# A change to a kernel

A Trainium2 kernel in Tile for eight cores. Each change is traced through the code before it is run; then its result is given, and at the end why.

## The inputs

From the reference program:

~~~python
D_MODEL = 1024
BATCH = 1
SEQ = 512
DEPTH = 2
CHUNK = 64
Q_BLOCK = 128
HEAD_DIM = 64
D_MIX = D_MODEL
A_HEADS = 6
A_LEFT_CHUNKS = 8
A_REL_MAX = 128
A_NUM_REL = CHUNK + A_REL_MAX
B_HEADS = 5
IDX_HEADS = 8
IDX_DIM = 32
TOPK_MAX = 256
C_HEADS = 5
C_Q_RANK = 384
C_KV_RANK = 256
C_NOPE = 64
C_ROPE = 32
C_V = 64
D_FF = 2816
ROPE_THETA = 10000.0
EPS = 1e-6
NEG = -1e30
A_W = A_HEADS * HEAD_DIM
B_W = B_HEADS * HEAD_DIM
C_W = C_HEADS * C_V
IN_SIZES = (A_W, A_W, A_W, B_W, B_W, B_W, IDX_HEADS * IDX_DIM, IDX_DIM, IDX_HEADS,
            C_Q_RANK, C_KV_RANK, C_ROPE)
D_IN = 3 * A_W + 3 * B_W + IDX_HEADS * IDX_DIM + IDX_DIM + IDX_HEADS + C_Q_RANK + C_KV_RANK + C_ROPE
kernel_name = "hybrid_streaming_chunkattn_dsa_mla_macaron"
_drawn_inputs = setup_float32
def setup_float32(seed: int = 0) -> dict:
    key = jax.random.key(0)
    ks = jax.random.split(key, 20)
    f32 = jnp.float32
    def nrm(k, shape, scale):
        return jax.random.normal(k, shape, f32) * scale
    def gain(k, n):
        return 1.0 + 0.02 * jax.random.normal(k, (DEPTH, n), f32)
    return {
        "x": jax.random.normal(ks[0], (BATCH, SEQ, D_MODEL), f32),
        "ffn1_norm": gain(ks[1], D_MODEL),
        "ffn1_w_gate": nrm(ks[2], (DEPTH, D_MODEL, D_FF), D_MODEL ** -0.5),
        "ffn1_w_up": nrm(ks[3], (DEPTH, D_MODEL, D_FF), D_MODEL ** -0.5),
        "ffn1_w_down": nrm(ks[4], (DEPTH, D_FF, D_MODEL), D_FF ** -0.5),
        "mix_norm": gain(ks[5], D_MODEL),
        "w_in": nrm(ks[6], (DEPTH, D_MODEL, D_IN), D_MODEL ** -0.5),
        "a_rel_bias": nrm(ks[7], (DEPTH, A_HEADS, A_NUM_REL), 0.1),
        "c_q_norm": gain(ks[8], C_Q_RANK),
        "c_kv_norm": gain(ks[9], C_KV_RANK),
        "c_w_uq": nrm(ks[10], (DEPTH, C_Q_RANK, C_HEADS * (C_NOPE + C_ROPE)), C_Q_RANK ** -0.5),
        "c_w_ukv": nrm(ks[11], (DEPTH, C_KV_RANK, C_HEADS * (C_NOPE + C_V)), C_KV_RANK ** -0.5),
        "w_out": nrm(ks[12], (DEPTH, D_MIX, D_MODEL), D_MIX ** -0.5),
        "ffn2_norm": gain(ks[13], D_MODEL),
        "ffn2_w_gate": nrm(ks[14], (DEPTH, D_MODEL, D_FF), D_MODEL ** -0.5),
        "ffn2_w_up": nrm(ks[15], (DEPTH, D_MODEL, D_FF), D_MODEL ** -0.5),
        "ffn2_w_down": nrm(ks[16], (DEPTH, D_FF, D_MODEL), D_FF ** -0.5),
        "final_norm": 1.0 + 0.02 * jax.random.normal(ks[17], (D_MODEL,), f32),
    }
def setup_float32(seed=0):
    import zlib
    import numpy as np
    out = dict(_drawn_inputs(seed))
    spreads = {}
    factors = {'ffn1_norm': 3.369,
     'mix_norm': 3.299,
     'a_rel_bias': 5.274,
     'c_q_norm': 8.0,
     'c_kv_norm': 8.0,
     'ffn2_norm': 4.291,
     'final_norm': 2.871}
    for name, (base, spread) in spreads.items():
        noise = np.random.default_rng([zlib.crc32(name.encode()), seed]).standard_normal(out[name].shape)
        drawn = base * np.exp(spread * noise) if base else spread * noise
        out[name] = __import__('jax').numpy.asarray(drawn.astype(out[name].dtype))
    for name, factor in factors.items():
        out[name] = (out[name] * factor).astype(out[name].dtype)
    return out
def setup_inputs():
    return {k: jnp.asarray(v).astype(jnp.bfloat16) for k, v in setup_float32(0).items()}
~~~

## The kernel

This version passes the check below.

~~~python
import numpy as np
import ml_dtypes
import concourse.bass as bass
from concourse import mybir
F16 = mybir.dt.float16
F32 = mybir.dt.float32
BF = mybir.dt.bfloat16
ACT = mybir.ActivationFunctionType
ALU = mybir.AluOpType
AX = mybir.AxisListType
PSUM = bass.MemoryType.PSUM
G8 = [list(range(8))]
ALL = ("core_a", "core_b", "hbm")
EPS = 1e-6
NSTEP = 19
def input_shard_spec():
    return {
        "x": (None, ALL, None),
        "ffn1_w_gate": (None, None, ALL),
        "ffn1_w_up": (None, None, ALL),
        "ffn1_w_down": (None, ALL, None),
        "ffn2_w_gate": (None, None, ALL),
        "ffn2_w_up": (None, None, ALL),
        "ffn2_w_down": (None, ALL, None),
    }
def _tables():
    bf = ml_dtypes.bfloat16
    t = {}
    pos = np.arange(512, dtype=np.float32)
    def rope_tab(d):
        inv = np.float32(10000.0) ** (-np.arange(0, d, 2, dtype=np.float32) / np.float32(d))
        ang = (pos[:, None] * inv[None, :]).astype(np.float32)
        rows = np.arange(128) % d % (d // 2)
        return np.cos(ang)[:, rows].T, np.sin(ang)[:, rows].T
    c64, s64 = rope_tab(64)
    c32, s32 = rope_tab(32)
    tab = np.stack([c64, s64, c32, s32], 1).astype(np.float32)
    t["rope"] = np.ascontiguousarray(tab.reshape(128, 4, 8, 64).transpose(2, 0, 1, 3))
    def rperm(d):
        m = np.zeros((128, 128), np.float32)
        h = d // 2
        for o in range(128):
            i = o % d
            if i < h:
                m[o + h, o] = -1.0
            else:
                m[o - h, o] = 1.0
        return m
    i64 = np.eye(64, dtype=np.float32)
    ii = np.concatenate([i64, i64], 0)
    t["cf"] = np.concatenate([rperm(64), rperm(32), ii, np.ones((128, 128), np.float32)], 1)
    jj = np.zeros((128, 128), np.float32)
    jj[:64, :64] = i64[::-1]
    jj[64:, 64:] = i64[::-1]
    two = np.zeros((128, 128), np.float32)
    two[:64, :64] = i64
    two[:64, 64:] = i64
    msel = np.zeros((128, 256), np.float32)
    msel[0, :] = 1.0
    msel[0, :64] = 0.0
    t["cb"] = np.concatenate([np.eye(128, dtype=np.float32), jj, two, np.ones((128, 128), np.float32), msel], 1).astype(bf)
    t["p2"] = np.ascontiguousarray(np.broadcast_to(2.0 ** -np.arange(1, NSTEP + 2), (64, NSTEP + 1))).astype(np.float32)
    t["ch"] = np.eye(128, dtype=np.float32).astype(np.float16)
    mask = np.where((np.arange(512) // 64)[None, :] <= np.arange(8)[:, None], 0.0, -1e30)
    t["mask"] = np.ascontiguousarray(np.broadcast_to(mask[:, None, :], (8, 128, 512))).astype(bf)
    m = np.zeros((8, 192, 576), np.float32)
    for r in range(8):
        tt = np.arange(576)
        rel = 64 * r + 63 - tt
        m[r, np.clip(rel, -63, 128) + 63, tt] = 1.0
    t["toep"] = np.ascontiguousarray(m.reshape(8, 2, 96, 576).transpose(0, 2, 1, 3)).astype(bf)
    return t
def kernel(tc, ins, outs):
    nc = tc.nc
    V, S, P, GP = nc.vector, nc.scalar, nc.tensor, nc.gpsimd
    tabs = {k: nc.inline_tensor(v, name="tab_" + k) for k, v in _tables().items()}
    from contextlib import ExitStack
    with ExitStack() as es:
        cpool = es.enter_context(tc.tile_pool(name="const", bufs=1))
        wpool = es.enter_context(tc.tile_pool(name="ffw", bufs=2))
        apool = es.enter_context(tc.tile_pool(name="atw", bufs=1))
        spool = es.enter_context(tc.tile_pool(name="sb", bufs=1))
        tpool = es.enter_context(tc.tile_pool(name="tmp", bufs=1))
        t2pool = es.enter_context(tc.tile_pool(name="tmp2", bufs=2))
        fpool = es.enter_context(tc.tile_pool(name="tmpf", bufs=5))
        ps = es.enter_context(tc.tile_pool(name="ps", bufs=6, space=PSUM))
        pm = es.enter_context(tc.tile_pool(name="pm", bufs=2, space=PSUM))
        def acc():
            return ps.tile([128, 512], F32, name="acc")
        def sm():
            return pm.tile([128, 512], F32, name="sm")
        pid = nc.sync.partition_id()
        xtok = spool.tile([64, 1024], BF, name="tok")
        nc.sync.dma_start(out=xtok[:], in_=ins["x"][0])
        cb = cpool.tile([128, 768], BF, name="cb")
        nc.sync.dma_start(out=cb[:], in_=tabs["cb"][:, :])
        idb, jjb, twob, oneb = (cb[:, i * 128:(i + 1) * 128] for i in range(4))
        msel = cb[:, 512:768]
        gst = cpool.tile([66, 128], BF, name="gst")
        goff = {}
        row = 0
        for nm in ("ffn1_norm", "mix_norm", "ffn2_norm", "c_q_norm", "c_kv_norm", "final_norm"):
            src = ins[nm]
            if nm == "final_norm":
                v = src[:].rearrange("(t p) -> t p", p=128)
            else:
                v = src[:, :].rearrange("l (t p) -> (l t) p", p=128)
            n = v.shape[0]
            nc.sync.dma_start(out=gst[row:row + n, :], in_=v)
            goff[nm] = (row, n // 2 if nm != "final_norm" else n)
            row += n
        cf = cpool.tile([128, 448], F32, name="cf")
        nc.sync.dma_start(out=cf[:], in_=tabs["cf"][:, :])
        r64, r32, ii2, onef = cf[:, 0:128], cf[:, 128:256], cf[:, 256:320], cf[:, 320:448]
        idh = cpool.tile([128, 128], F16, name="idh")
        nc.sync.dma_start(out=idh[:], in_=tabs["ch"][:, :])
        ffw, attw = {}, {}
        pend = []
        issued = []
        DEP = mybir.DependencyInfo(mybir.DependencyClass.Sync, mybir.DependencyReason.DATA)
        OUTST = 3
        def later(out, in_):
            pend.append((out, in_))
        def pump(n, after=None):
            for i in range(min(n, len(pend))):
                out, in_ = pend.pop(0)
                d = nc.sync.dma_start(out=out, in_=in_)
                if after is not None and i == 0:
                    tc.add_manual_dep(d.ins, after.ins.name, DEP, reason="prefetch window")
                if len(issued) >= OUTST:
                    tc.add_manual_dep(d.ins, issued[-OUTST].ins.name, DEP, reason="few prefetches in flight")
                issued.append(d)
        def plan_ffn(l, which):
            g = wpool.tile([128, 8, 352], BF, name="wg")
            u = wpool.tile([128, 8, 352], BF, name="wu")
            d = wpool.tile([128, 3, 1024], BF, name="wd")
            wg_, wu_ = ins[which + "_w_gate"], ins[which + "_w_up"]
            for h in range(2):
                for t, w_ in ((g, wg_), (u, wu_)):
                    later(t[:, h * 4:(h + 1) * 4, :], w_[l, h * 512:(h + 1) * 512].rearrange("(k p) f -> p k f", p=128))
            wdn = ins[which + "_w_down"][l]
            later(d[:, 0:2, :], wdn[0:256, :].rearrange("(k p) f -> p k f", p=128))
            later(d[0:96, 2, :], wdn[256:352, :])
            ffw[l, which] = (g, u, d)
        def plan_att(l):
            wt = apool.tile([128, 8, 3080], BF, name="win")
            for c0, c1 in ((1152, 3080), (0, 1152)):
                for k in range(8):
                    later(wt[:, k, c0:c1], ins["w_in"][l, k * 128:(k + 1) * 128, c0:c1])
            w = [wt[:, k, :] for k in range(8)]
            uq = apool.tile([128, 3, 480], BF, name="uq")
            ukv = apool.tile([128, 2, 640], BF, name="ukv")
            later(uq[:], ins["c_w_uq"][l].rearrange("(k p) f -> p k f", p=128))
            later(ukv[:], ins["c_w_ukv"][l].rearrange("(k p) f -> p k f", p=128))
            attw[l] = [w, wt, uq, ukv]
        def plan_wo(l):
            wo = apool.tile([128, 8, 1024], BF, name="wo")
            for t in range(0, 8, 2):
                later(wo[:, t:t + 2, :], ins["w_out"][l, t * 128:(t + 2) * 128].rearrange("(k p) f -> p k f", p=128))
            attw[l].append(wo)
        def repl_att(l):
            w, wt, uq, ukv = attw[l]
            wrep = apool.tile([128, 8, 2, 4, 32], BF, name="wrep")
            uqn = apool.tile([128, 3, 5, 64], BF, name="uqn")
            ukn = apool.tile([128, 2, 5, 64], BF, name="ukn")
            uqr = apool.tile([128, 3, 5, 4, 32], BF, name="uqr")
            for i, c in ((0, 2368), (1, 3048)):
                GP.tensor_copy(wrep[:, :, i, :, :], wt[:, :, c:c + 32].unsqueeze(2).to_broadcast([128, 8, 4, 32]))
            GP.tensor_copy(ukn[:], ukv[:].rearrange("p k (h c) -> p k h c", c=128)[:, :, :, 0:64])
            uqv = uq[:].rearrange("p k (h c) -> p k h c", c=96)
            GP.tensor_copy(uqn[:], uqv[:, :, :, 0:64])
            for k in range(3):
                GP.tensor_copy(uqr[:, k], uqv[:, k, :, 64:96].unsqueeze(2).to_broadcast([128, 5, 4, 32]))
            attw[l] = [w, wrep, uqn, uqr, ukn, ukv]
        plan_ffn(0, "ffn1")
        pump(6)
        ropet = cpool.tile([128, 4, 64], F32, name="ropet")
        nc.sync.dma_start(out=ropet[:], in_=tabs["rope"][bass.ds(pid, 1)].rearrange("o p a b -> (o p) a b"))
        maskt = cpool.tile([128, 512], BF, name="maskt")
        nc.sync.dma_start(out=maskt[:], in_=tabs["mask"][bass.ds(pid, 1)].rearrange("o p a -> (o p) a"))
        toep = fpool.tile([96, 2, 576], BF, name="f2k")
        nc.sync.dma_start(out=toep[:], in_=tabs["toep"][bass.ds(pid, 1)].rearrange("o p a b -> (o p) a b"))
        brow = cpool.tile([12, 192], BF, name="brow")
        nc.sync.dma_start(out=brow[:], in_=ins["a_rel_bias"][:, :, :].rearrange("l h r -> (l h) r"))
        gps = pm.tile([128, 66], BF, name="sm")
        P.transpose(gps[:], gst[:], idb[0:66, 0:66])
        gains = cpool.tile([128, 66], F32, name="gains")
        V.tensor_copy(gains[:], gps[:])
        def gain(nm, l):
            r0, n = goff[nm]
            return gains[:, r0 + l * n: r0 + (l + 1) * n]
        xps = pm.tile([128, 8, 64], BF, name="sm")
        for k in range(8):
            P.transpose(xps[:, k, :], xtok[:, k * 128:(k + 1) * 128], idb[0:64, 0:64])
        xT = spool.tile([128, 8, 64], F32, name="xT")
        V.tensor_copy(xT[:], xps[:])
        mhalf = cpool.tile([64, 1], F32, name="mhalf")
        GP.memset(mhalf[:], -0.5)
        p2 = cpool.tile([64, NSTEP + 1], F32, name="p2")
        nc.sync.dma_start(out=p2[:], in_=tabs["p2"][:, :])
        QD = cpool.tile([128, 2, 8, 128], F16, name="QD")
        GP.memset(QD[:], 0.0)
        QI = cpool.tile([128, 2, 8, 64], F16, name="QI")
        GP.memset(QI[:], 0.0)
        XB = cpool.tile([128, 6, 64], F32, name="XB")
        GP.memset(XB[:], 0.0)
        bps = pm.tile([96, 2, 12], BF, name="sm")
        for i in range(2):
            P.transpose(bps[:, i, :], brow[:, i * 96:(i + 1) * 96], idb[0:12, 0:12])
        bT = cpool.tile([96, 2, 12], BF, name="bT")
        V.tensor_copy(bT[:], bps[:])
        ev = fpool.tile([12, 576], BF, name="f2k")
        for c0, c1 in ((0, 288), (288, 576)):
            p_ = sm()
            for i in range(2):
                P.matmul(p_[0:12, 0:288], lhsT=bT[:, i, :], rhs=toep[:, i, c0:c1], start=(i == 0), stop=(i == 1))
            V.tensor_copy(ev[:, c0:c1], p_[0:12, 0:288])
        edr = nc.dram_tensor("edr", [12, 576], BF)
        nc.sync.dma_start(out=edr[:, :], in_=ev[:])
        bias = {}
        for l in range(2):
            bt = cpool.tile([128, 3, 512], BF, name=f"bias{l}")
            base = edr[:, :]
            for t in range(3):
                for g in range(2):
                    hrow = l * 6 + 2 * t + g
                    src = bass.AP(base.tensor, hrow * 576, [[1, 64], [1, 512]])
                    nc.sync.dma_start(out=bt[g * 64:(g + 1) * 64, t, :], in_=src)
            GP.tensor_tensor(bt[:], bt[:], maskt[:].unsqueeze(1).to_broadcast([128, 3, 512]), op=ALU.add)
            bias[l] = bt
        def exchange(*jobs):
            with tc.collective(replica_groups=G8, shared_outs=[j[0] for j in jobs], sems=len(jobs)) as cc:
                for (o, i, kw), sem in zip(jobs, cc.sems):
                    inc = cc.remote_dma_broadcast_einops(o, i, remote_sem=sem, **kw)
                    cc.wait_inc(sem, inc, acquire=[o])
        def norm(x, nt, gn, precise):
            D = nt * 128
            hn = max(1, nt // 2)
            sq = fpool.tile([128, nt, 64], F32, name="f2k")
            p_ = sm()
            for k0, k1 in ((0, hn), (hn, nt)):
                S.activation(sq[:, k0:k1, :], x[:, k0:k1, :], ACT.Square)
                for k in range(k0, k1):
                    P.matmul(p_[0:64, 0:1], lhsT=sq[:, k, :], rhs=onef[:, 0:1], start=(k == 0), stop=(k == nt - 1))
            xg = fpool.tile([128, nt, 64], F32, name="f2k")
            for k0, k1 in ((0, hn), (hn, nt)):
                V.tensor_tensor(xg[:, k0:k1, :], x[:, k0:k1, :], gn[:, k0:k1].unsqueeze(2).to_broadcast([128, k1 - k0, 64]), op=ALU.mult)
            v = tpool.tile([64, 1], F32, name="nv")
            V.tensor_scalar(v[:], p_[0:64, 0:1], 1.0 / D, EPS, op0=ALU.mult, op1=ALU.add)
            rs = tpool.tile([64, 1], F32, name="nrs")
            GP.tensor_tensor(rs[:], v[:], mhalf[:], op=ALU.pow)
            dr = tpool.tile([64, 64], F32, name="ndr")
            V.tensor_scalar(dr[:], ii2[0:64, :], rs[:], None, op0=ALU.mult)
            p2_ = sm()
            P.matmul(p2_[:, 0:64], lhsT=onef[0:64, :], rhs=dr[:], start=True, stop=True)
            hi = tpool.tile([128, nt, 64], F16, name=f"nhi{nt}")
            lo = tpool.tile([128, nt, 64], F16, name=f"nlo{nt}") if precise else None
            for k0, k1 in ((0, hn), (hn, nt)):
                rb = p2_[:, 0:64].unsqueeze(1).to_broadcast([128, k1 - k0, 64])
                if not precise:
                    V.tensor_tensor(hi[:, k0:k1, :], xg[:, k0:k1, :], rb, op=ALU.mult)
                    continue
                V.tensor_tensor(xg[:, k0:k1, :], xg[:, k0:k1, :], rb, op=ALU.mult)
                S.copy(hi[:, k0:k1, :], xg[:, k0:k1, :])
                V.tensor_tensor(lo[:, k0:k1, :], xg[:, k0:k1, :], hi[:, k0:k1, :], op=ALU.subtract)
            return hi, lo
        def ffn(l, which, precise, npre=0):
            wg, wu, wd = ffw[l, which]
            parts = norm(xT[:], 8, gain(which + "_norm", l), precise)
            parts = [p_ for p_ in parts if p_ is not None]
            HT = []
            jobs = []
            for i, p_ in enumerate(parts):
                big = spool.tile([128, 2, 8, 256], F16, name=f"b{i}")
                for h in range(2):
                    t = big[:, h]
                    HT.append(t)
                    jobs.append((t, p_[:, h * 4:(h + 1) * 4, :].rearrange("p a b -> p (a b)"), dict(repeat="R p c -> S p R c")))
            exchange(*jobs)
            np_ = len(parts)
            G = [acc() for _ in range(3)]
            U = [acc() for _ in range(3)]
            MS = (128, 128, 96)
            for i in range(np_):
                for h in range(2):
                    ht = HT[2 * i + h].rearrange("p r (k t) -> p r k t", k=4)
                    for f in range(3):
                        for w, o in ((wg, G[f]), (wu, U[f])):
                            for k in range(4):
                                mm1 = P.matmul(o[0:MS[f], :], lhsT=w[:, h * 4 + k, f * 128:f * 128 + MS[f]], rhs=ht[:, :, k, :],
                                         start=(i == 0 and h == 0 and k == 0), stop=(i == np_ - 1 and h == 1 and k == 3))
                                if npre:
                                    pump(npre, mm1)
                                    npre = 0
            acts = []
            for f in range(3):
                M = MS[f]
                th = fpool.tile([128, 512], F32, name="f2k")
                S.activation(th[0:M, :], G[f][0:M, :], ACT.Tanh, scale=0.5)
                a1 = fpool.tile([128, 512], F32, name="f2k")
                V.scalar_tensor_tensor(a1[0:M, :], th[0:M, :], 1.0, G[f][0:M, :], op0=ALU.add, op1=ALU.mult)
                hi = spool.tile([128, 512], F16, name=f"ah{f}")
                if precise:
                    a2 = fpool.tile([128, 512], F32, name="f2k")
                    V.tensor_tensor(a2[0:M, :], a1[0:M, :], U[f][0:M, :], op=ALU.mult)
                    S.copy(hi[0:M, :], a2[0:M, :])
                    lo = spool.tile([128, 512], F16, name=f"al{f}")
                    V.tensor_tensor(lo[0:M, :], a2[0:M, :], hi[0:M, :], op=ALU.subtract)
                    acts.append((hi, lo))
                else:
                    V.tensor_tensor(hi[0:M, :], a1[0:M, :], U[f][0:M, :], op=ALU.mult)
                    acts.append((hi,))
            yp = [spool.tile([128, 2, 8, 256], F16, name=f"b{2 + i}") for i in range(np_)]
            yr = [spool.tile([128, 2, 8, 256], F16, name=f"b{i}") for i in range(np_)]
            for dt in range(8):
                y = acc()
                n = 0
                for f in range(3):
                    for a in acts[f]:
                        P.matmul(y[:], lhsT=wd[0:MS[f], f, dt * 128:(dt + 1) * 128], rhs=a[0:MS[f], :],
                                 start=(n == 0), stop=(n == 3 * np_ - 1))
                        n += 1
                h, k = dt // 4, dt % 4
                yv = y[:].rearrange("p (r t) -> p r t", r=8)
                dst = yp[0][:, h, :, k * 64:(k + 1) * 64]
                if dt % 2 == 0 or precise:
                    S.copy(dst, yv)
                else:
                    V.tensor_copy(dst, yv)
                if precise:
                    V.tensor_tensor(yp[1][:, h, :, k * 64:(k + 1) * 64], yv, dst, op=ALU.subtract)
            jobs = []
            for h in range(2):
                for i in range(np_):
                    jobs.append((yr[i][:, h], yp[i][:, h], dict(rearrange="R p S c -> S p R c")))
            exchange(*jobs)
            for h in range(2):
                y = sm()
                n = 0
                for i in range(np_):
                    for r in range(8):
                        P.matmul(y[:, 0:256], lhsT=idh[:], rhs=yr[i][:, h, r, :], start=(n == 0), stop=(n == 8 * np_ - 1))
                        n += 1
                xv = xT[:, h * 4:(h + 1) * 4, :].rearrange("p a b -> p (a b)")
                V.scalar_tensor_tensor(xv, y[:, 0:256], 0.25, xv, op0=ALU.mult, op1=ALU.add)
        def attn(l, precise, npre):
            w, wrep, uqn, uqr, ukn, ukv = attw[l]
            hs = [p_ for p_ in norm(xT[:], 8, gain("mix_norm", l), precise) if p_ is not None]
            nh = len(hs)
            def proj(out, col):
                n = 0
                for p_ in hs:
                    for k in range(8):
                        P.matmul(out, lhsT=col(w[k]) if not isinstance(col, int) else wrep[:, k, col].rearrange("p a b -> p (a b)"), rhs=p_[:, k, :], start=(n == 0), stop=(n == 8 * nh - 1))
                        n += 1
            def cols(a, n=128):
                return lambda t: t[:, a:a + n]
            def rot(x, nt, rm, ci, precise_out):
                p_ = sm()
                for a in range(0, nt, 8):
                    b_ = min(nt, a + 8)
                    P.matmul(p_[:, a * 64:b_ * 64], lhsT=rm, rhs=x[:, a:b_, :], start=True, stop=True)
                t1 = fpool.tile([128, 8, 64], F32, name="f2k")
                cb_ = ropet[:, ci, :].unsqueeze(1).to_broadcast([128, nt, 64])
                sb_ = ropet[:, ci + 1, :].unsqueeze(1).to_broadcast([128, nt, 64])
                GP.tensor_tensor(t1[:, 0:nt, :], x, cb_, op=ALU.mult)
                t2 = fpool.tile([128, 8, 64], F32, name="f2k")
                V.tensor_tensor(t2[:, 0:nt, :], p_[:, 0:nt * 64].rearrange("p (a b) -> p a b", b=64), sb_, op=ALU.mult)
                return t1, t2
            pI = sm()
            proj(pI[:, 0:64], cols(2112))
            proj(pI[:, 64:128], cols(2240))
            proj(pI[:, 128:192], 0)
            proj(pI[:, 192:256], 1)
            xi = fpool.tile([128, 4, 64], F32, name="f2k")
            S.copy(xi[:], pI[:, 0:256].rearrange("p (a b) -> p a b", b=64))
            t1, t2 = rot(xi[:], 4, r32, 2, precise)
            ri = fpool.tile([128, 4, 64], F32, name="f2k")
            V.tensor_tensor(ri[:], t1[:, 0:4, :], t2[:, 0:4, :], op=ALU.add)
            rh = tpool.tile([128, 2, 4, 64], F16, name="rh")
            S.copy(rh[:, 0], ri[:])
            NI = 2 if precise else 1
            if precise:
                V.tensor_tensor(rh[:, 1], ri[:], rh[:, 0], op=ALU.subtract)
            ksrc = spool.tile([128, 3, 64], F16, name="ksrc")
            V.tensor_copy(ksrc[:, 0:NI, :], rh[:, 0:NI, 2, :])
            V.tensor_copy(ksrc[:, 2, :], rh[:, 0, 3, :])
            if precise:
                V.tensor_copy(ksrc[64:96, 2, :], rh[64:96, 1, 3, :])
            for j in range(4):
                sl = slice(32 * j, 32 * j + 32)
                for q_ in range(NI):
                    (V if q_ else GP).tensor_copy(QI[sl, q_, j::4, :], rh[sl, q_, 0:2, :])
            KX = spool.tile([128, 3072], F16, name="b2")
            KI = KX[:, 0:1536].rearrange("p (r a b) -> p r a b", r=8, a=3)
            KR = KI[:, :, 2, :]
            KL = KX[:, 1536:3072].rearrange("p (r b) -> p r b", r=8)
            if not precise:
                V.tensor_copy(ksrc[:, 1, :], rh[:, 0, 2, :])
            exchange((KX[:, 0:1536].rearrange("p (r b) -> p r b", r=8), ksrc[:].rearrange("p a b -> p (a b)"), dict(repeat="R p c -> S p R c")))
            pw = sm()
            for g in range(2):
                n = 0
                for p_ in hs:
                    for k in range(8):
                        P.matmul(pw[64 * g:64 * g + 64, 0:8], lhsT=p_[:, k, :], rhs=w[k][:, 2400:2408],
                                 start=(n == 0), stop=(n == 8 * nh - 1))
                        n += 1
            iw = tpool.tile([128, 4], F32, name="iw")
            V.tensor_copy(iw[0:64, :], pw[0:64, 0:8:2])
            V.tensor_copy(iw[64:128, :], pw[64:128, 1:8:2])
            Dw = tpool.tile([128, 4, 64], F32, name="Dw")
            for p4 in range(4):
                V.tensor_scalar(Dw[:, p4, :], ii2, iw[:, p4:p4 + 1], None, op0=ALU.mult)
            kts = spool.tile([128, 8, 64], F16, name="kts")
            pA = sm()
            for i in range(6):
                proj(pA[:, i * 64:(i + 1) * 64], cols(i * 128))
            pAv = pA[:, 0:384].rearrange("p (a b) -> p a b", b=64)
            S.copy(kts[:, 0:3, :], pAv[:, 3:6, :])
            for g in range(2):
                sl = slice(64 * g, 64 * g + 64)
                S.activation(QD[sl, 0, 0:3, 64 * g:64 * g + 64], pAv[sl, 0:3, :], ACT.Copy, scale=0.125)
            vs = spool.tile([64, 1024], F16, name="tok")
            for c0, wc, n_ in ((0, 768, 384), (384, 1792, 320)):
                pv = sm()
                for k in range(8):
                    P.matmul(pv[0:64, 0:n_], lhsT=hs[0][:, k, :], rhs=w[k][:, wc:wc + n_], start=(k == 0), stop=(k == 7))
                S.copy(vs[:, c0:c0 + n_], pv[0:64, 0:n_])
            KT = spool.tile([128, 4096], F16, name="b1")
            KTa = KT[:, 0:1536].rearrange("p (r b) -> p r b", r=8)
            KTb = KT[:, 1536:4096].rearrange("p (r b) -> p r b", r=8)
            KTav = KTa.rearrange("p r (t k) -> p r t k", k=64)
            KTbv = KTb.rearrange("p r (t k) -> p r t k", k=64)
            VT = spool.tile([128, 4, 1024], F16, name="b0")
            exchange((KTa, kts[:, 0:3, :].rearrange("p a b -> p (a b)"), dict(repeat="R p c -> S p R c")),
                     (VT[:, :, 0:704], vs[:, 0:704], dict(repeat="R (a b) c -> S (R a) b c", sizes=dict(a=16, b=4))))
            pS = acc()
            for p4 in range(4):
                pd = acc()
                terms = [(0, 0), (1, 0), (0, 1)] if precise else [(0, 0)]
                for n, (qa, ka) in enumerate(terms):
                    P.matmul(pd[:], lhsT=QI[:, qa, 2 * p4:2 * p4 + 2, :], rhs=KI[:, :, ka, :], start=(n == 0), stop=(n == len(terms) - 1))
                rlu = fpool.tile([128, 512], F32, name="f2k")
                S.activation(rlu[:], pd[:], ACT.Relu)
                P.matmul(pS[0:64, :], lhsT=Dw[:, p4, :], rhs=rlu[:], start=(p4 == 0), stop=(p4 == 3))
            sS = tpool.tile([64, 512], F32, name="sS")
            rmx = tpool.tile([64, 1], F32, name="rmx")
            rmn = tpool.tile([64, 1], F32, name="rmn")
            V.tensor_reduce(rmx[:], pS[0:64, :], axis=AX.X, op=ALU.max)
            V.tensor_reduce(rmn[:], pS[0:64, :], axis=AX.X, op=ALU.min)
            V.tensor_tensor(sS[:], pS[0:64, :], maskt[0:64, :], op=ALU.add)
            rng = tpool.tile([64, 1], F32, name="rng")
            V.tensor_tensor(rng[:], rmx[:], rmn[:], op=ALU.subtract)
            steps = tpool.tile([64, NSTEP + 1], F32, name="steps")
            V.tensor_scalar(steps[:], p2[:], rng[:], None, op0=ALU.mult)
            thr = tpool.tile([64, NSTEP + 1], F32, name="thr")
            junk = tpool.tile([64, 512], BF, name="junk")
            cnt = tpool.tile([64, 1], F32, name="cnt")
            ge = tpool.tile([64, 1], F32, name="ge")
            V.tensor_tensor(thr[:, 0:1], rmn[:], steps[:, 0:1], op=ALU.add)
            for i in range(NSTEP):
                c_ = thr[:, i:i + 1]
                V.tensor_scalar(junk[:], sS[:], c_, 0.0, op0=ALU.is_ge, op1=ALU.add, accum_out=cnt[:])
                last = i == NSTEP - 1
                V.tensor_scalar(ge[:], cnt[:], 127.5, steps[:, i:i + 1], op0=ALU.is_ge, op1=ALU.mult)
                V.scalar_tensor_tensor(thr[:, i + 1:i + 2], ge[:], c_, steps[:, i:i + 1] if last else steps[:, i + 1:i + 2],
                                       op0=ALU.add, op1=ALU.subtract)
            mB = tpool.tile([64, 512], BF, name="mB")
            V.tensor_scalar(mB[:], sS[:], thr[:, NSTEP:NSTEP + 1], -1e30, op0=ALU.is_lt, op1=ALU.mult)
            pC = sm()
            for i in range(2):
                proj(pC[:, i * 64:(i + 1) * 64], cols(2792 + i * 128))
            for i in range(3):
                proj(pC[:, (2 + i) * 64:(3 + i) * 64], cols(2408 + i * 128))
            xc = tpool.tile([128, 5, 64], F32, name="xc")
            S.copy(xc[:], pC[:, 0:320].rearrange("p (a b) -> p a b", b=64))
            ckv = [p_ for p_ in norm(xc[:, 0:2, :], 2, gain("c_kv_norm", l), precise) if p_ is not None]
            cq = [p_ for p_ in norm(xc[:, 2:5, :], 3, gain("c_q_norm", l), precise) if p_ is not None]
            pB = sm()
            for i, (a, n_) in enumerate(((1152, 128), (1280, 128), (1408, 64), (1472, 128), (1600, 128), (1728, 64))):
                proj(pB[0:n_, i * 64:(i + 1) * 64], cols(a, n_))
            pBv = pB[:, 0:384].rearrange("p (a b) -> p a b", b=64)
            S.activation(XB[:, 0:2, :], pBv[:, 0:2, :], ACT.Copy, scale=0.125)
            S.activation(XB[0:64, 2, :], pBv[0:64, 2, :], ACT.Copy, scale=0.125)
            S.copy(XB[:, 3:5, :], pBv[:, 3:5, :])
            S.copy(XB[0:64, 5, :], pBv[0:64, 5, :])
            t1, t2 = rot(XB[:], 6, r64, 0, False)
            for g in range(2):
                sl = slice(64 * g, 64 * g + 64)
                nt = 3 if g == 0 else 2
                V.tensor_tensor(QD[sl, 0, 3:3 + nt, 64 * g:64 * g + 64], t1[sl, 0:nt, :], t2[sl, 0:nt, :], op=ALU.add)
                V.tensor_tensor(kts[sl, 3:3 + nt, :], t1[sl, 3:3 + nt, :], t2[sl, 3:3 + nt, :], op=ALU.add)
            pK = sm()
            def cproj(out, nk, col, parts):
                n = 0
                for p_ in parts:
                    for k in range(nk):
                        P.matmul(out, lhsT=col(k), rhs=p_[:, k, :], start=(n == 0), stop=(n == len(parts) * nk - 1))
                        n += 1
            def hd(wt, h0, n_):
                return lambda k: wt[:, k, h0:h0 + n_, :].rearrange("p h c -> p (h c)")
            cproj(pK[64:128, 0:64], 2, hd(ukn, 0, 1), ckv)
            cproj(pK[:, 64:128], 2, hd(ukn, 1, 2), ckv)
            cproj(pK[:, 128:192], 2, hd(ukn, 3, 2), ckv)
            pKv = pK[:, 0:192].rearrange("p (a b) -> p a b", b=64)
            S.copy(kts[64:128, 5, :], pKv[64:128, 0, :])
            S.copy(kts[:, 6:8, :], pKv[:, 1:3, :])
            if precise:
                klo = spool.tile([128, 3, 64], F16, name="klo")
                GP.memset(klo[0:64, 0, :], 0.0)
                V.tensor_tensor(klo[64:128, 0, :], pKv[64:128, 0, :], kts[64:128, 5, :], op=ALU.subtract)
                V.tensor_tensor(klo[:, 1:3, :], pKv[:, 1:3, :], kts[:, 6:8, :], op=ALU.subtract)
            pv = sm()
            for k in range(2):
                P.matmul(pv[0:64, 0:320], lhsT=ckv[0][:, k, :],
                         rhs=ukv[:, k, :].rearrange("p (h c) -> p h c", c=128)[:, :, 64:128], start=(k == 0), stop=(k == 1))
            vc = spool.tile([64, 320], F16, name="vc")
            S.copy(vc[:], pv[0:64, 0:320])
            jobs = [(KTb, kts[:, 3:8, :].rearrange("p a b -> p (a b)"), dict(repeat="R p c -> S p R c"))]
            if precise:
                jobs.append((KL, klo[:].rearrange("p a b -> p (a b)"), dict(repeat="R p c -> S p R c")))
                KLv = KL.rearrange("p r (t k) -> p r t k", k=64)
            jobs.append((VT[:, :, 704:1024], vc[:], dict(repeat="R (a b) c -> S (R a) b c", sizes=dict(a=16, b=4))))
            exchange(*jobs)
            sc = 96.0 ** -0.5
            pQ = sm()
            cproj(pQ[64:128, 0:64], 3, hd(uqn, 0, 1), cq)
            cproj(pQ[:, 64:128], 3, hd(uqn, 1, 2), cq)
            cproj(pQ[:, 128:192], 3, hd(uqn, 3, 2), cq)
            for g in range(2):
                sl = slice(64 * g, 64 * g + 64)
                t0 = 0 if g == 1 else 1
                src = pQ[sl, t0 * 64:192].rearrange("p (a b) -> p a b", b=64)
                dst = QD[sl, 0, 5 + t0:8, 64 * g:64 * g + 64]
                if precise:
                    qf = fpool.tile([128, 3, 64], F32, name="f2k")
                    S.activation(qf[sl, t0:3, :], src, ACT.Copy, scale=sc)
                    GP.tensor_copy(dst, qf[sl, t0:3, :])
                    GP.tensor_tensor(QD[sl, 1, 5 + t0:8, 64 * g:64 * g + 64], qf[sl, t0:3, :], dst, op=ALU.subtract)
                else:
                    S.activation(dst, src, ACT.Copy, scale=sc)
            pR = sm()
            for h in range(5):
                cproj(pR[:, h * 64:(h + 1) * 64], 3,
                      (lambda h_: lambda k: uqr[:, k, h_].rearrange("p a b -> p (a b)"))(h), cq)
            xr = fpool.tile([128, 5, 64], F32, name="f2k")
            S.activation(xr[:], pR[:, 0:320].rearrange("p (a b) -> p a b", b=64), ACT.Copy, scale=sc)
            t1, t2 = rot(xr[:], 5, r32, 2, precise)
            qr = spool.tile([128, 6, 64], F16, name="qr")
            GP.memset(qr[:, 0, :], 0.0)
            V.tensor_tensor(qr[:, 1:6, :], t1[:, 0:5, :], t2[:, 0:5, :], op=ALU.add)
            KRR = 32
            if precise:
                rr = fpool.tile([128, 5, 64], F32, name="f2k")
                V.tensor_tensor(rr[32:64], t1[32:64, 0:5, :], t2[32:64, 0:5, :], op=ALU.add)
                V.tensor_tensor(qr[32:64, 1:6, :], rr[32:64], qr[32:64, 1:6, :], op=ALU.subtract)
                KRR = 96
            oT = spool.tile([128, 8, 64], F16, name="oT")
            for t in (0, 1, 2, 6, 7, 3, 4, 5):
                s_ = acc()
                mm = []
                if t < 3:
                    mm.append((jjb, bias[l][:, t, :]))
                kt = KTav[:, :, t, :] if t < 3 else KTbv[:, :, t - 3, :]
                mm.append((QD[:, 0, t, :], kt))
                if precise and t >= 5:
                    mm.append((QD[:, 1, t, :], kt))
                    mm.append((QD[:, 0, t, :], KLv[:, :, t - 5, :]))
                if t >= 5:
                    mm.append((qr[0:KRR, 2 * t - 10:2 * t - 8, :], KR[0:KRR, :, :]))
                    mm.append((msel[0:1, 0:128] if t == 5 else msel[0:1, 128:256], maskt[0:1, :]))
                if t in (3, 4):
                    mm.append((twob[0:64, :], mB[:]))
                if t == 5:
                    mm.append((idb[0:64, :], mB[:]))
                for n, (a, b_) in enumerate(mm):
                    mi = P.matmul(s_[:], lhsT=a, rhs=b_, start=(n == 0), stop=(n == len(mm) - 1))
                if t == 6:
                    plan_wo(l)
                    wo = attw[l][-1]
                    plan_ffn(l, "ffn2")
                    pump(10, mi)
                nmx = t2pool.tile([128, 1], F32, name="nmx")
                V.tensor_reduce(nmx[:], s_[:], axis=AX.X, op=ALU.max, negate=True)
                pr = t2pool.tile([128, 512], F16, name="pr")
                den = t2pool.tile([128, 1], F32, name="den")
                S.activation(pr[:], s_[:], ACT.Exp, bias=nmx[:], accum_out=den[:])
                rd = t2pool.tile([128, 1], F32, name="rd")
                V.reciprocal(rd[:], den[:])
                dg = t2pool.tile([128, 128], F16, name="dg")
                V.tensor_scalar(dg[:], idh[:], rd[:], None, op0=ALU.mult)
                pt = acc()
                for b_ in range(4):
                    P.matmul(pt[:, b_ * 128:(b_ + 1) * 128], lhsT=pr[:, b_::4], rhs=dg[:], start=True, stop=True)
                pts = t2pool.tile([128, 4, 128], F16, name="pts")
                S.copy(pts[:], pt[:].rearrange("p (a b) -> p a b", b=128))
                po = sm()
                for g in range(2):
                    for b_ in range(4):
                        P.matmul(po[64 * g:64 * g + 64, 0:64], lhsT=VT[:, b_, (2 * t + g) * 64:(2 * t + g + 1) * 64],
                                 rhs=pts[:, b_, 64 * g:64 * g + 64], start=(b_ == 0), stop=(b_ == 3))
                S.copy(oT[:, t, :], po[:, 0:64])
            pO = acc()
            for dt in range(8):
                for t in range(8):
                    P.matmul(pO[:, dt * 64:(dt + 1) * 64], lhsT=wo[:, t, dt * 128:(dt + 1) * 128], rhs=oT[:, t, :],
                             start=(t == 0), stop=(t == 7))
            V.tensor_tensor(xT[:], xT[:], pO[:].rearrange("p (a b) -> p a b", b=64), op=ALU.add)
        plan_att(0)
        ffn(0, "ffn1", True, 18)
        repl_att(0)
        attn(0, True, 0)
        plan_ffn(1, "ffn1")
        plan_att(1)
        ffn(0, "ffn2", False, 12)
        ffn(1, "ffn1", False, 18)
        repl_att(1)
        attn(1, False, 0)
        ffn(1, "ffn2", False)
        yh, _ = norm(xT[:], 8, gain("final_norm", 0), False)
        yt = pm.tile([64, 8, 128], F16, name="sm")
        for k in range(8):
            P.transpose(yt[:, k, :], yh[:, k, :], idh[:])
        yo = spool.tile([64, 1024], BF, name="tok")
        V.tensor_copy(yo[:], yt[:].rearrange("p a b -> p (a b)"))
        YO = spool.tile([128, 4, 1024], BF, name="b3")
        exchange((YO[:], yo[:], dict(repeat="R (a b) c -> S (R a) b c", sizes=dict(a=16, b=4))))
        nc.sync.dma_start(out=outs[0][0].rearrange("(p b) c -> p b c", b=4), in_=YO[:])
~~~

## The check

Each version is built for the chip and then run in the instruction-level simulator with its race detector on. The run must end, and the outputs must be finite and agree with the reference within bounds. A version can fail by a data race, a semaphore race, a deadlock, NaN or inf, wrong values, a read of memory that it has not written, or a refusal by the build. The simulator fills memory that was never written with NaN and refuses most reads of bytes that still belong to an earlier tile. Tile gives a tile its slot at its first write; tiles of one tag take their slots in the order in which the code first writes them, while other ready work may be reordered; a deadlock over slots is found when the kernel is built. The race detector takes semaphore waits and drains, with what follows from them, as order. Queue order serves between TensorE's matmuls and transposes, except in the row-tile case below; on another engine it does not order a compute instruction's write after an earlier compute instruction's read, whatever the distance. It also counts as data races, when nothing orders them, two engines on one PSUM bank and 32-partition quadrant, reads included; two matmuls from different row tiles of one tiling mode into one bank and quadrant; and two Pool instructions in which different Q7 cores both read or both write the same 16 partitions, the cores being counted from each operand's start partition. A wait on an engine's compute instruction covers its earlier compute instructions. Most reads of SBUF or PSUM bytes last written under another tensor's name are refused, padding included.

## Change 1, to the kernel above

~~~diff
--- before.py
+++ after.py
@@ -81,6 +81,7 @@
         apool = es.enter_context(tc.tile_pool(name="atw", bufs=1))
         spool = es.enter_context(tc.tile_pool(name="sb", bufs=1))
         tpool = es.enter_context(tc.tile_pool(name="tmp", bufs=1))
+        t3pool = es.enter_context(tc.tile_pool(name="tmp3", bufs=3))
         t2pool = es.enter_context(tc.tile_pool(name="tmp2", bufs=2))
         fpool = es.enter_context(tc.tile_pool(name="tmpf", bufs=5))
         ps = es.enter_context(tc.tile_pool(name="ps", bufs=6, space=PSUM))
@@ -125,7 +126,7 @@
             for i in range(min(n, len(pend))):
                 out, in_ = pend.pop(0)
                 d = nc.sync.dma_start(out=out, in_=in_)
-                if after is not None and i == 0:
+                if after is not None:
                     tc.add_manual_dep(d.ins, after.ins.name, DEP, reason="prefetch window")
                 if len(issued) >= OUTST:
                     tc.add_manual_dep(d.ins, issued[-OUTST].ins.name, DEP, reason="few prefetches in flight")
@@ -204,30 +205,32 @@
         GP.memset(QI[:], 0.0)
         XB = cpool.tile([128, 6, 64], F32, name="XB")
         GP.memset(XB[:], 0.0)
-        bps = pm.tile([96, 2, 12], BF, name="sm")
-        for i in range(2):
-            P.transpose(bps[:, i, :], brow[:, i * 96:(i + 1) * 96], idb[0:12, 0:12])
-        bT = cpool.tile([96, 2, 12], BF, name="bT")
-        V.tensor_copy(bT[:], bps[:])
-        ev = fpool.tile([12, 576], BF, name="f2k")
-        for c0, c1 in ((0, 288), (288, 576)):
-            p_ = sm()
+        def build_bias():
+            bps = pm.tile([96, 2, 12], BF, name="sm")
             for i in range(2):
-                P.matmul(p_[0:12, 0:288], lhsT=bT[:, i, :], rhs=toep[:, i, c0:c1], start=(i == 0), stop=(i == 1))
-            V.tensor_copy(ev[:, c0:c1], p_[0:12, 0:288])
-        edr = nc.dram_tensor("edr", [12, 576], BF)
-        nc.sync.dma_start(out=edr[:, :], in_=ev[:])
-        bias = {}
-        for l in range(2):
-            bt = cpool.tile([128, 3, 512], BF, name=f"bias{l}")
-            base = edr[:, :]
-            for t in range(3):
-                for g in range(2):
-                    hrow = l * 6 + 2 * t + g
-                    src = bass.AP(base.tensor, hrow * 576, [[1, 64], [1, 512]])
-                    nc.sync.dma_start(out=bt[g * 64:(g + 1) * 64, t, :], in_=src)
-            GP.tensor_tensor(bt[:], bt[:], maskt[:].unsqueeze(1).to_broadcast([128, 3, 512]), op=ALU.add)
-            bias[l] = bt
+                P.transpose(bps[:, i, :], brow[:, i * 96:(i + 1) * 96], idb[0:12, 0:12])
+            bT = cpool.tile([96, 2, 12], BF, name="bT")
+            V.tensor_copy(bT[:], bps[:])
+            ev = fpool.tile([12, 576], BF, name="f2k")
+            for c0, c1 in ((0, 288), (288, 576)):
+                p_ = sm()
+                for i in range(2):
+                    P.matmul(p_[0:12, 0:288], lhsT=bT[:, i, :], rhs=toep[:, i, c0:c1], start=(i == 0), stop=(i == 1))
+                V.tensor_copy(ev[:, c0:c1], p_[0:12, 0:288])
+            edr = nc.dram_tensor("edr", [12, 576], BF)
+            nc.sync.dma_start(out=edr[:, :], in_=ev[:])
+            bias = {}
+            for l in range(2):
+                bt = cpool.tile([128, 3, 512], BF, name=f"bias{l}")
+                base = edr[:, :]
+                for t in range(3):
+                    for g in range(2):
+                        hrow = l * 6 + 2 * t + g
+                        src = bass.AP(base.tensor, hrow * 576, [[1, 64], [1, 512]])
+                        nc.sync.dma_start(out=bt[g * 64:(g + 1) * 64, t, :], in_=src)
+                GP.tensor_tensor(bt[:], bt[:], maskt[:].unsqueeze(1).to_broadcast([128, 3, 512]), op=ALU.add)
+                bias[l] = bt
+            return bias
         def exchange(*jobs):
             with tc.collective(replica_groups=G8, shared_outs=[j[0] for j in jobs], sems=len(jobs)) as cc:
                 for (o, i, kw), sem in zip(jobs, cc.sems):
@@ -421,6 +424,49 @@
             for g in range(2):
                 sl = slice(64 * g, 64 * g + 64)
                 S.activation(QD[sl, 0, 0:3, 64 * g:64 * g + 64], pAv[sl, 0:3, :], ACT.Copy, scale=0.125)
+            pS = acc()
+            pds = []
+            terms = [(0, 0), (1, 0), (0, 1)] if precise else [(0, 0)]
+            for p4 in range(4):
+                pd = acc()
+                for n, (qa, ka) in enumerate(terms):
+                    P.matmul(pd[:], lhsT=QI[:, qa, 2 * p4:2 * p4 + 2, :], rhs=KI[:, :, ka, :], start=(n == 0), stop=(n == len(terms) - 1))
+                pds.append(pd)
+            for p4 in range(4):
+                rlu = fpool.tile([128, 512], F32, name="f2k")
+                S.activation(rlu[:], pds[p4][:], ACT.Relu)
+                P.matmul(pS[0:64, :], lhsT=Dw[:, p4, :], rhs=rlu[:], start=(p4 == 0), stop=(p4 == 3))
+            sS = tpool.tile([64, 512], F32, name="sS")
+            rmx = tpool.tile([64, 1], F32, name="rmx")
+            lo_ = tpool.tile([64, NSTEP + 1], F32, name="lo_")
+            b_ = tpool.tile([64, NSTEP + 1], F32, name="b_")
+            g_ = tpool.tile([64, NSTEP + 1], F32, name="g_")
+            V.tensor_reduce(rmx[:], pS[0:64, :], axis=AX.X, op=ALU.max)
+            V.tensor_reduce(lo_[:, 0:1], pS[0:64, :], axis=AX.X, op=ALU.min)
+            V.tensor_tensor(sS[:], pS[0:64, :], maskt[0:64, :], op=ALU.add)
+            rng = tpool.tile([64, 1], F32, name="rng")
+            V.tensor_tensor(rng[:], rmx[:], lo_[:, 0:1], op=ALU.subtract)
+            st = tpool.tile([64, NSTEP + 1], F32, name="steps")
+            V.tensor_scalar(st[:], p2[:], rng[:], None, op0=ALU.mult)
+            junk = tpool.tile([64, 512], BF, name="junk")
+            cnt = tpool.tile([64, NSTEP], F32, name="cnt")
+            def col(t, i):
+                return t[:, i:i + 1]
+            for i in range(NSTEP):
+                base, off = (col(lo_, 0), col(st, 0)) if i == 0 else (col(b_, i), col(g_, i - 1))
+                V.scalar_tensor_tensor(junk[:], sS[:], base, off.to_broadcast([64, 512]), op0=ALU.subtract, op1=ALU.is_ge,
+                                       accum_out=col(cnt, i))
+                if i + 1 < NSTEP:
+                    if i == 0:
+                        GP.tensor_scalar(col(b_, 1), col(lo_, 0), col(st, 1), None, op0=ALU.add)
+                    else:
+                        GP.tensor_scalar(col(b_, i + 1), col(lo_, i - 1), col(g_, i - 1), col(st, i + 1), op0=ALU.add, op1=ALU.add)
+                if i > 0:
+                    GP.tensor_scalar(col(lo_, i), col(lo_, i - 1), col(g_, i - 1), None, op0=ALU.add)
+                V.tensor_scalar(col(g_, i), col(cnt, i), 127.5, col(st, i), op0=ALU.is_ge, op1=ALU.mult)
+            V.tensor_tensor(col(lo_, NSTEP), col(lo_, NSTEP - 1), col(g_, NSTEP - 1), op=ALU.add)
+            mB = tpool.tile([64, 512], BF, name="mB")
+            V.tensor_scalar(mB[:], sS[:], col(lo_, NSTEP), -1e30, op0=ALU.is_lt, op1=ALU.mult)
             vs = spool.tile([64, 1024], F16, name="tok")
             for c0, wc, n_ in ((0, 768, 384), (384, 1792, 320)):
                 pv = sm()
@@ -435,39 +481,6 @@
             VT = spool.tile([128, 4, 1024], F16, name="b0")
             exchange((KTa, kts[:, 0:3, :].rearrange("p a b -> p (a b)"), dict(repeat="R p c -> S p R c")),
                      (VT[:, :, 0:704], vs[:, 0:704], dict(repeat="R (a b) c -> S (R a) b c", sizes=dict(a=16, b=4))))
-            pS = acc()
-            for p4 in range(4):
-                pd = acc()
-                terms = [(0, 0), (1, 0), (0, 1)] if precise else [(0, 0)]
-                for n, (qa, ka) in enumerate(terms):
-                    P.matmul(pd[:], lhsT=QI[:, qa, 2 * p4:2 * p4 + 2, :], rhs=KI[:, :, ka, :], start=(n == 0), stop=(n == len(terms) - 1))
-                rlu = fpool.tile([128, 512], F32, name="f2k")
-                S.activation(rlu[:], pd[:], ACT.Relu)
-                P.matmul(pS[0:64, :], lhsT=Dw[:, p4, :], rhs=rlu[:], start=(p4 == 0), stop=(p4 == 3))
-            sS = tpool.tile([64, 512], F32, name="sS")
-            rmx = tpool.tile([64, 1], F32, name="rmx")
-            rmn = tpool.tile([64, 1], F32, name="rmn")
-            V.tensor_reduce(rmx[:], pS[0:64, :], axis=AX.X, op=ALU.max)
-            V.tensor_reduce(rmn[:], pS[0:64, :], axis=AX.X, op=ALU.min)
-            V.tensor_tensor(sS[:], pS[0:64, :], maskt[0:64, :], op=ALU.add)
-            rng = tpool.tile([64, 1], F32, name="rng")
-            V.tensor_tensor(rng[:], rmx[:], rmn[:], op=ALU.subtract)
-            steps = tpool.tile([64, NSTEP + 1], F32, name="steps")
-            V.tensor_scalar(steps[:], p2[:], rng[:], None, op0=ALU.mult)
-            thr = tpool.tile([64, NSTEP + 1], F32, name="thr")
-            junk = tpool.tile([64, 512], BF, name="junk")
-            cnt = tpool.tile([64, 1], F32, name="cnt")
-            ge = tpool.tile([64, 1], F32, name="ge")
-            V.tensor_tensor(thr[:, 0:1], rmn[:], steps[:, 0:1], op=ALU.add)
-            for i in range(NSTEP):
-                c_ = thr[:, i:i + 1]
-                V.tensor_scalar(junk[:], sS[:], c_, 0.0, op0=ALU.is_ge, op1=ALU.add, accum_out=cnt[:])
-                last = i == NSTEP - 1
-                V.tensor_scalar(ge[:], cnt[:], 127.5, steps[:, i:i + 1], op0=ALU.is_ge, op1=ALU.mult)
-                V.scalar_tensor_tensor(thr[:, i + 1:i + 2], ge[:], c_, steps[:, i:i + 1] if last else steps[:, i + 1:i + 2],
-                                       op0=ALU.add, op1=ALU.subtract)
-            mB = tpool.tile([64, 512], BF, name="mB")
-            V.tensor_scalar(mB[:], sS[:], thr[:, NSTEP:NSTEP + 1], -1e30, op0=ALU.is_lt, op1=ALU.mult)
             pC = sm()
             for i in range(2):
                 proj(pC[:, i * 64:(i + 1) * 64], cols(2792 + i * 128))
@@ -557,7 +570,7 @@
                 V.tensor_tensor(qr[32:64, 1:6, :], rr[32:64], qr[32:64, 1:6, :], op=ALU.subtract)
                 KRR = 96
             oT = spool.tile([128, 8, 64], F16, name="oT")
-            for t in (0, 1, 2, 6, 7, 3, 4, 5):
+            def scores(t):
                 s_ = acc()
                 mm = []
                 if t < 3:
@@ -578,29 +591,42 @@
                     mi = P.matmul(s_[:], lhsT=a, rhs=b_, start=(n == 0), stop=(n == len(mm) - 1))
                 if t == 6:
                     plan_wo(l)
-                    wo = attw[l][-1]
                     plan_ffn(l, "ffn2")
                     pump(10, mi)
-                nmx = t2pool.tile([128, 1], F32, name="nmx")
+                nmx = t3pool.tile([128, 1], F32, name="nmx")
                 V.tensor_reduce(nmx[:], s_[:], axis=AX.X, op=ALU.max, negate=True)
-                pr = t2pool.tile([128, 512], F16, name="pr")
-                den = t2pool.tile([128, 1], F32, name="den")
+                pr = t3pool.tile([128, 512], F16, name="pr")
+                den = t3pool.tile([128, 1], F32, name="den")
                 S.activation(pr[:], s_[:], ACT.Exp, bias=nmx[:], accum_out=den[:])
-                rd = t2pool.tile([128, 1], F32, name="rd")
+                rd = t3pool.tile([128, 1], F32, name="rd")
                 V.reciprocal(rd[:], den[:])
-                dg = t2pool.tile([128, 128], F16, name="dg")
+                dg = t3pool.tile([128, 128], F16, name="dg")
                 V.tensor_scalar(dg[:], idh[:], rd[:], None, op0=ALU.mult)
+                return pr, dg
+            def transp(pr, dg):
                 pt = acc()
                 for b_ in range(4):
                     P.matmul(pt[:, b_ * 128:(b_ + 1) * 128], lhsT=pr[:, b_::4], rhs=dg[:], start=True, stop=True)
-                pts = t2pool.tile([128, 4, 128], F16, name="pts")
+                pts = t3pool.tile([128, 4, 128], F16, name="pts")
                 S.copy(pts[:], pt[:].rearrange("p (a b) -> p a b", b=128))
+                return pts
+            def values(t, pts):
                 po = sm()
                 for g in range(2):
                     for b_ in range(4):
                         P.matmul(po[64 * g:64 * g + 64, 0:64], lhsT=VT[:, b_, (2 * t + g) * 64:(2 * t + g + 1) * 64],
                                  rhs=pts[:, b_, 64 * g:64 * g + 64], start=(b_ == 0), stop=(b_ == 3))
                 S.copy(oT[:, t, :], po[:, 0:64])
+            order = (0, 1, 2, 6, 7, 3, 4, 5)
+            sc_, pt_ = {}, {}
+            for i in range(len(order) + 3):
+                if i < len(order):
+                    sc_[i] = scores(order[i])
+                if 0 <= i - 2 < len(order):
+                    pt_[i - 2] = transp(*sc_.pop(i - 2))
+                if 0 <= i - 3 < len(order):
+                    values(order[i - 3], pt_.pop(i - 3))
+            wo = attw[l][-1]
             pO = acc()
             for dt in range(8):
                 for t in range(8):
@@ -609,6 +635,7 @@
             V.tensor_tensor(xT[:], xT[:], pO[:].rearrange("p (a b) -> p a b", b=64), op=ALU.add)
         plan_att(0)
         ffn(0, "ffn1", True, 18)
+        bias = build_bias()
         repl_att(0)
         attn(0, True, 0)
         plan_ffn(1, "ffn1")
~~~

### Trace

1. The hunks, in order.
 - Pool `t3pool`, `bufs=3`, is added; `t2pool` stays.
 - `pump`: every prefetch, not only the first, gets the dependency on `after`.
 - Bias code becomes `build_bias()`: tags `sm`, `f2k`, `bT`, `bias0/1`, DRAM `edr`; `toep` and `brow` are read later.
 - The index scores and the bisection move ahead of the `KTa`/`VT` exchange. Four `pd` and one `pS` are live in `acc`. New tags are `lo_`, `b_`, `g_`; `cnt` becomes [64,19]; `rmn`, `thr`, `ge` go.
 - The old block is removed.
 - The attention loop splits into `scores`, `transp`, `values`, skewed by 2 and 3; tags `nmx pr den rd dg pts` move to `t3pool`.
 - `bias = build_bias()` is called after the first `ffn`.

2. `pump`. `pump(18, mm1)` pops the 18 loads of `plan_att(0)` (16 for `win`, then `uq`, `ukv`). Each waits for `mm1`, and for the third load back, `issued[-3]`. Does `mm1` depend on one of them? It reads `wg` half 0, loaded by the earlier `pump(6)`, and the exchanged activations. No cycle. `pump(10, mi)` pops 4 + 6 loads behind the last score matmul of t=6, which reads neither `wo` nor the new FFN weights. Clean.

3. `toep` held longer. `toep = fpool.tile([96, 2, 576], BF, name="f2k")` is written by its DMA early and last read in `build_bias`, after `ffn(0, ...)`. Can `ffn` run with four of five `f2k` slots? `norm` keeps `sq` and `xg`, two. Each f keeps `th`, `a1`, `a2`, and `th` is dead after `a1`. Three live tiles fit in four free slots. `ev` is first written after `bT` and while `toep` lives, so two slots go to the bias build, and its instructions depend on nothing in `attn`. With slots taken from a free pool, no wait closes a loop.

4. Names in `build_bias`. `bias` is assigned in `kernel` before `attn(0, ...)` is called, and `scores` reads it through the closure. `edr` is written by one DMA and read by twelve, with the dependency on the same DRAM tensor. `maskt` has been loaded already. No unwritten byte is read.

5. PSUM for the early scores. First writes come in the order `pd0`, `pd1`, `pd2`, `pd3`, `pS`: five of six `acc` slots. `pd0` is read by `S.activation(rlu[:], pds[p4][:], ACT.Relu)`, which needs an `f2k` slot freed by the preceding `pS` matmul. `KI`, `QI` and `Dw` are all produced above the insertion point. Nothing blocks.

6. Bisection by hand. At i=0 the test is `sS - lo0 >= st0`, that is `sS >= lo0 + rng/2`. GpSimd writes `b_1 = lo0 + st1`; VectorE writes `g_0`. At i=1, `sS - b_1 >= g_0`, a threshold of `lo0 + st1 + g_0`; `b_2 = lo0 + g_0 + st2`, `lo_1 = lo0 + g_0`. At i=9, `b_9 = lo_7 + g_7 + st_9 = lo_8 + st_9`, and adding `g_8` gives `lo_9 + st_9`. At i=18 no `b_` is written; `lo_18 = lo_17 + g_17`, and after the loop `lo_19 = lo_18 + g_18`. The old final value is the same lower bound. With 64 visible keys `cnt` stays at most 64, every `g_` is 0, `lo_19` is the row minimum and only the -1e30 entries drop. Columns run to 19 in `lo_`, 18 in the others; every one is written before it is read.

7. Operand rules there. Both SBUF inputs of the `scalar_tensor_tensor` start at partition 0, so no quadrant mismatch. The GpSimd operands are all SBUF, from partition 0, so each Q7 core stays on its own partitions. That `accum_out` on `scalar_tensor_tensor` sums is not stated by the Trainium skill; it is left open and carries some risk.

8. Shadowed names. `b_` is a tile now, but `rot`, `scores`, `transp` and `values` bind their own `b_`. `col` is a parameter inside `proj` and `cproj`. `wo = attw[l][-1]` is read after the loop, once `plan_wo` has appended it.

9. Attention skew. At trip 2, `pr` of trips 0, 1, 2 are live and `transp(0)` follows: three slots. At trip 3 `scores(6)` takes the slot freed by `transp(0)`. At most two `pts` are live when `transp` for i-2 runs before `values` for i-3. Trips 8 to 10 only drain. `acc` needs a few slots. No deadlock.

10. Space. Three copies where two were is growth, and the large weight tiles suggest a full SBUF, so the bytes per partition are added up, each tile rounded up to 32.
 - `const`: cb 1536, gst 256, cf 1792, idh 256, ropet 1024, maskt 1024, brow 384, gains 288, mhalf 32, p2 96, QD 4096, QI 2048, XB 1536, bT 64, biases 6144: 20576.
 - `ffw`: 2 × (5632 + 5632 + 6144) = 34816.
 - `atw`: 49280 + 2880 + 2560 + 16384 + 4096 + 1920 + 1280 + 3840 = 82240.
 - `sb`: tok 2048, xT 2048, b0–b3 32768, ah/al 6144, ksrc 384, kts 1024, klo 384, vc 640, qr 768, oT 1024: 47232.
 - `tmpf`: 5 × 2304 (`toep` sets the maximum) = 11520.
 - `tmp` before: nv 32, nrs 32, ndr 256, nhi/nlo 3328, rh 1024, iw 32, Dw 1024, sS 2048, junk 1024, mB 1024, xc 1280 are 11104; rmx, rmn, rng, cnt, ge 160 and steps, thr 192 make 11456.
 - `tmp2` before: 2 × (96 + 1024 + 256 + 1024) = 4800.

11. Total before: 20576 + 34816 + 82240 + 47232 + 11520 + 11456 + 4800 = 212640. The Trainium skill's SBUF page gives 224 KiB less 16 KiB of descriptor scratch, about 208 KiB usable, 212992 bytes. The old version has 352 bytes left.

12. Total after: `tmp3` takes 3 × 2400 = 7200, and `tmp2`, now without tiles, takes nothing: +2400. In `tmp`, rmx and rng 64 plus lo_, b_, g_, steps, cnt at 96 each, 480, replace 352: +192. The sum is 215232, over by 2240. Without any rounding it is 214684, still over by 1692. Does any pool close early to give space back? All are entered on the one `ExitStack`, so they coexist. The allocation has no room.

13. Weighing. The schedule, arithmetic, PSUM slots and names hold. The one failure met is the SBUF total, at build and on every schedule; the accumulator of `scalar_tensor_tensor` comes second. The doubt is whether the usable limit is exactly 212992 bytes. The forecast is a refusal by the build for lack of SBUF space.

Verdict before the run: the build refuses it (chance of passing: 22 in 100).

### Result

The version was refused by the build.

~~~text
ValueError: Not enough space for pool "tmpf" with 11.25 kb per partition, max_allocated=0 in MemoryType.SB. There was 8.90625 kb per partition left
Pool allocated at kernel.py:98
~~~

## Trying a fix

Steps 10 to 12 found it: `tmpf` needs 5 × 2304 = 11520 bytes, the message's 11.25 kb, and 8.90625 kb is 9120, so 2400 are missing. Step 12 counted 2240 over, so 160 more bytes are unavailable. Storage must shrink while the three-deep score pipeline stays.

~~~diff
--- before.py
+++ after.py
@@ -180,5 +180,5 @@
         maskt = cpool.tile([128, 512], BF, name="maskt")
         nc.sync.dma_start(out=maskt[:], in_=tabs["mask"][bass.ds(pid, 1)].rearrange("o p a -> (o p) a"))
-        toep = fpool.tile([96, 2, 576], BF, name="f2k")
+        toep = apool.tile([96, 2, 576], BF, name="wo")
         nc.sync.dma_start(out=toep[:], in_=tabs["toep"][bass.ds(pid, 1)].rearrange("o p a b -> (o p) a b"))
         brow = cpool.tile([12, 192], BF, name="brow")
@@ -466,5 +466,5 @@
                 V.tensor_scalar(col(g_, i), col(cnt, i), 127.5, col(st, i), op0=ALU.is_ge, op1=ALU.mult)
             V.tensor_tensor(col(lo_, NSTEP), col(lo_, NSTEP - 1), col(g_, NSTEP - 1), op=ALU.add)
-            mB = tpool.tile([64, 512], BF, name="mB")
+            mB = tpool.tile([64, 512], BF, name="junk")
             V.tensor_scalar(mB[:], sS[:], col(lo_, NSTEP), -1e30, op0=ALU.is_lt, op1=ALU.mult)
             vs = spool.tile([64, 1024], F16, name="tok")
@@ -608,5 +608,5 @@
                 for b_ in range(4):
                     P.matmul(pt[:, b_ * 128:(b_ + 1) * 128], lhsT=pr[:, b_::4], rhs=dg[:], start=True, stop=True)
-                pts = t3pool.tile([128, 4, 128], F16, name="pts")
+                pts = t2pool.tile([128, 4, 128], F16, name="pts")
                 S.copy(pts[:], pt[:].rearrange("p (a b) -> p a b", b=128))
                 return pts
~~~

`f2k` falls to 2048 bytes, saving 1280; `mB` sharing `junk` saves 1024; two `pts` save 1024. That is 3328 against 2400, leaving 928. `toep` is last read before the first `wo` load, `junk` is finished before `mB`, and only two `pts` are live, so slot waits point backwards. Remaining risks are the untested sum in `scalar_tensor_tensor` and Pool order around the moved bias additions. A pass is likelier than not. Chance of passing: 73 in 100.

The patched version passed the check.

The run confirms that the 3328 bytes saved are enough, and the check, which is not a chip, found no fault in the shared tags. By the count all three edits are needed: the largest pair saves 2304 bytes, 96 short of the 2400. This cures the fault. Given up are the third slot of `pts`, and separate storage for `mB` and `junk`, so the next layer's first `junk` write waits for the readers of `mB`.

## Why change 1 failed

The deciding rule is the message's: every pool must fit in a partition together with the others, and all are entered on one `ExitStack`. The two growths, 2400 in the softmax pools and 192 in `tmp`, make 2592. Before the change two softmax copies and the smaller bisection tags left 192 bytes spare, which protected the same `tmpf` line.

On a chip. The build refuses this version, so no program exists and nothing reaches a chip.

The trace in hindsight. The forecast of a refusal was right, and the cause too. Steps 10 to 12 decided it.

Three figures are off. Step 11, "352 bytes left": by the message 192 (the other pools take 203712, so 212832 are available, 160 below 212992; the printed tiles do not show where those go). Step 12, "over by 2240": 2400; its "over by 1692" is low by the same 160, so 1852.

Step 5, "needs an `f2k` slot freed by the preceding `pS` matmul", is false: four `rlu` tiles meet five slots, and the earlier `f2k` readers do not depend on `pS`, so no `rlu` has to wait for that matmul.

The doubt in step 7 about the accumulator of `scalar_tensor_tensor` is settled for the simulator only: the patched version keeps that line and passed. The doubt in step 13 about the exact limit is settled by the message: it is lower than assumed, and the new total exceeds either figure.

To carry over. When a change raises a pool's `bufs` or adds tags in a kernel whose SBUF is nearly full, add up every pool in bytes per partition, each tag at its largest tile times `bufs`, and leave margin for a few hundred bytes that the printed tiles do not show.
